# A change to a kernel

A Trainium2 kernel in Tile for eight cores. Each change is traced through the code before it is run; then its result is given, and at the end why.

## The inputs

From the reference program:

~~~python
D_MODEL = 1024
BATCH = 1
SEQ = 256
DEPTH = 2
GRID_W = 64
CTX_LEN = 256
EPS = 1e-6
N_MOD = 9
MIX_W = D_MODEL
POOL_W = MIX_W // 4
GLA_W = MIX_W // 4
ATT_W = MIX_W // 4
FNET_W = MIX_W - POOL_W - GLA_W - ATT_W
POOL_WINDOWS = (2, 4, 8, 16)
POOL_GW = POOL_W // len(POOL_WINDOWS)
GLA_HEADS = 4
GLA_DV = GLA_W // GLA_HEADS
GLA_DK = GLA_DV // 2
GLA_RANK = 16
GLA_TAU = 16.0
GLA_CHUNK = 64
ATT_HD = 64
ATT_QH = ATT_W // ATT_HD
ATT_KVH = 2
ATT_GROUP = ATT_QH // ATT_KVH
ROPE_FREQS = ATT_HD // 4
ROPE_THETA = 10000.0
Q_BLOCK = 128
FNET_HEADS = 4
FNET_HD = FNET_W // FNET_HEADS
D_FF = 2816
PROJ_SIZES = (POOL_W,
              GLA_HEADS * GLA_DK, GLA_HEADS * GLA_DK, GLA_W, GLA_RANK, GLA_RANK, GLA_W,
              ATT_QH * ATT_HD, ATT_KVH * ATT_HD, ATT_KVH * ATT_HD,
              FNET_W)
D_IN = sum(PROJ_SIZES)
kernel_name = 'hybrid_parallel_group_diffusion_block'
_drawn_inputs = setup_float32
def setup_float32(seed: int = 0) -> dict:
    key = jax.random.key(0)
    ks = jax.random.split(key, 24)
    f32 = jnp.float32
    L, D = DEPTH, D_MODEL
    def nrm(k, shape, s):
        return jax.random.normal(k, shape, f32) * s
    return {
        'x': nrm(ks[0], (BATCH, SEQ, D), 1.0),
        'c': nrm(ks[1], (BATCH, D), 1.0),
        'ctx': nrm(ks[2], (BATCH, CTX_LEN, D), 1.0),
        'c_ctx': nrm(ks[3], (D,), 1.0),
        'w_mod': nrm(ks[4], (L, D, N_MOD * D), 0.5 * D ** -0.5),
        'b_mod': nrm(ks[5], (L, N_MOD * D), 0.01),
        'norm_g': 1.0 + nrm(ks[6], (L, 3, D), 0.02),
        'ffn_wg': nrm(ks[7], (L, 2, D, D_FF), D ** -0.5),
        'ffn_wu': nrm(ks[8], (L, 2, D, D_FF), D ** -0.5),
        'ffn_wd': nrm(ks[9], (L, 2, D_FF, D), D_FF ** -0.5),
        'w_in': nrm(ks[10], (L, D, D_IN), D ** -0.5),
        'w_out': nrm(ks[11], (L, MIX_W, D), MIX_W ** -0.5),
        'pool_w': nrm(ks[12], (L, len(POOL_WINDOWS), POOL_GW, POOL_GW), POOL_GW ** -0.5),
        'pool_scale': 1.0 + nrm(ks[13], (L, POOL_W), 0.1),
        'gla_wa': nrm(ks[14], (L, 2, GLA_RANK, GLA_HEADS * GLA_DK), GLA_RANK ** -0.5),
        'gla_ba': nrm(ks[15], (L, 2, GLA_HEADS * GLA_DK), 0.1),
        'gla_norm': 1.0 + nrm(ks[16], (L, GLA_DV), 0.02),
        'att_qnorm': 1.0 + nrm(ks[17], (L, ATT_HD), 0.02),
        'att_knorm': 1.0 + nrm(ks[18], (L, ATT_HD), 0.02),
        'fnet_w': nrm(ks[19], (L, FNET_W, FNET_W), FNET_W ** -0.5),
        'final_norm': 1.0 + nrm(ks[20], (D,), 0.02),
    }
def setup_float32(seed=0):
    import zlib
    import numpy as np
    out = dict(_drawn_inputs(seed))
    spreads = {}
    factors = {'b_mod': 4.073,
     'norm_g': 5.725,
     'pool_scale': 2.929,
     'gla_ba': 8.0,
     'gla_norm': 8.0,
     'att_qnorm': 8.0,
     'att_knorm': 8.0,
     'final_norm': 2.955}
    for name, (base, spread) in spreads.items():
        noise = np.random.default_rng([zlib.crc32(name.encode()), seed]).standard_normal(out[name].shape)
        drawn = base * np.exp(spread * noise) if base else spread * noise
        out[name] = __import__('jax').numpy.asarray(drawn.astype(out[name].dtype))
    for name, factor in factors.items():
        out[name] = (out[name] * factor).astype(out[name].dtype)
    return out
def setup_inputs():
    return {k: jnp.asarray(v).astype(jnp.bfloat16) for k, v in setup_float32(0).items()}
~~~

## The kernel

This version passes the check below. Parts that the changes do not touch are left out, as marked.

~~~python
import heapq
import ml_dtypes
import numpy as np
from concourse import bass, mybir
from concourse.kernels.custom_comms.mesh import tile_mesh_einops_device
BF = mybir.dt.bfloat16
HF = mybir.dt.float16
HS = 64.0
F32 = mybir.dt.float32
I32 = mybir.dt.int32
ACT = mybir.ActivationFunctionType
ALU = mybir.AluOpType
AX = mybir.AxisListType
GROUPS = [list(range(8))]
EPS = 1e-6
EPS_HI = float(np.float32(EPS).astype(ml_dtypes.bfloat16))
EPS_LO = EPS - EPS_HI
ALLC = ("core_a", "core_b", "hbm")
FT = [(0, 128), (128, 128), (256, 96)]
STREAMS = ("C", "L")
def input_shard_spec():
    return {
        "x": (None, ALLC, None),
        "ctx": (None, ALLC, None),
        "ffn_wg": (None, None, None, ALLC),
        "ffn_wu": (None, None, None, ALLC),
        "ffn_wd": (None, None, ALLC, None),
    }
def _constants():
# ... lines 30 to 39 left out
    for w in (2, 4, 8, 16):
        lo = np.clip(n - w // 2, 0, 256)
        hi = np.clip(n + w - w // 2, 0, 256)
        p = ((n[None, :] >= lo[:, None]) & (n[None, :] < hi[:, None])) / (hi - lo)[:, None]
        pools.append((p - np.eye(256)).T)
    out["pool"] = np.stack(pools)
    j = np.arange(128)[:, None]
    i = np.arange(128)[None, :]
    same64, same32 = j // 64 == i // 64, j // 32 == i // 32
    mask = np.zeros((128, 2, 2, 128))
# ... lines 50 to 70 left out
    tot = np.zeros((128, 4))
    tot[:, 0:2] = j // 64 == np.arange(2)[None, :]
    tot[:, 2:4] = j // 64 == 1 - np.arange(2)[None, :]
    out["dec"] = np.concatenate([dec.reshape(128, -1), tot], 1) / 16
    sel = np.zeros((2, 128, 2, 128))
# ... lines 76 to 80 left out
    half[0, :, 0] = half[1, :, 1] = 1.0
    res = {k: np.ascontiguousarray(v.astype(np.float16 if k in ("dec", "sel") else ml_dtypes.bfloat16)) for k, v in out.items()}
    res["half"] = np.ascontiguousarray(half.reshape(256, 2).astype(np.float32))
    return res
def _constants32():
    tok = np.arange(256)
    freqs = 10000.0 ** (-np.arange(16) / 16)
    ang = np.stack([(tok // 64)[:, None] * freqs, (tok % 64)[:, None] * freqs], 1)
    cos, sin = np.cos(ang), np.sin(ang)
    tc_ = np.stack([cos, cos], 2).reshape(256, 64)
# ... lines 91 to 97 left out
def kernel(tc, ins, outs, dbg=None):
# ... lines 99 to 103 left out
    with tc.sbuf_pool(name="cst", bufs=1) as cp, \
# ... lines 105 to 107 left out
        def const(shape, dt, name):
            return cp.tile(shape, dt, name=name)
        def bank(dt=F32, cols=512, parts=128):
            return pp.tile([parts, cols], dt, name="bank", tag="bank", bufs=8)
        def wtile(shape, name, bufs=2, dt=BF):
            return wp.tile(shape, dt, name=name, tag=name, bufs=bufs)
        def act(shape, dt, name, bufs=1):
            return ap.tile(shape, dt, name=name, tag=name, bufs=bufs)
        def dump(name, ap_):
            if dbg is not None:
                dbg(nc, name, ap_)
        stage = const([72, 128], BF, "stage")
# ... lines 120 to 126 left out
        identh = const([128, 128], HF, "identh")
        nc.gpsimd.tensor_copy(identh[:], identb[:])
        wmods = []
        for l, lo, n in ((0, 0, 3), (0, 3072, 6), (1, 0, 3), (1, 3072, 6)):
            wmods.append([l, lo, n, None])
        def wm_tile(k):
            l, lo, n, _ = wmods[k]
            wmods[k][3] = cp.tile([128, 8, n * 128], BF, name=f"wmod{k}", tag=f"wmod{k % 2}", bufs=1)
            return wmods[k][3]
        def wm_src(k):
            l, lo, n, _ = wmods[k]
            return ins["w_mod"][l, :, bass.ds(pid * (n * 128) + lo, n * 128)].rearrange("(c p) n -> p c n", p=128)
# ... lines 139 to 142 left out
        nc.sync.dma_start(out=stage[64:72, :], in_=ins["final_norm"][:].rearrange("(a b) -> a b", b=128))
        last_pe, held = [None], [None]
        def mm(*args, **kw):
            last_pe[0] = nc.tensor.matmul(*args, **kw)
            return last_pe[0]
        def ld(out, in_):
            i = nc.sync.dma_start(out=out, in_=in_)
            if held[0] is not None:
                tc.add_manual_dep(i.ins, held[0].ins.name,
                                  mybir.DependencyInfo(mybir.DependencyClass.Sync, mybir.DependencyReason.DATA), reason="pace")
        def load_wmod(k):
            t, src = wm_tile(k), wm_src(k)
            n = 2 if wmods[k][2] == 3 else 4
            for h in range(n):
                w = 8 // n
                ld(out=t[:, w * h:w * h + w, :], in_=src[:, w * h:w * h + w, :])
                yield
        ffnw = {}
        def load_ffn(l, j):
            g = wtile([128, 8, 352], "wg", 2)
            u = wtile([128, 8, 352], "wu", 2)
            d = wtile([128, 3, 1024], "wd", 2)
            ffnw[l, j] = [g, u, d]
            for t, name in ((g, "ffn_wg"), (u, "ffn_wu")):
                src = ins[name][l, j].rearrange("(c p) n -> p c n", p=128)
                for h in range(2):
                    ld(out=t[:, 4 * h:4 * h + 4, :], in_=src[:, 4 * h:4 * h + 4, :])
                    yield
            ld(out=d[:, 0:2, :], in_=ins["ffn_wd"][l, j, 0:256, :].rearrange("(c p) n -> p c n", p=128))
            yield
            ld(out=d[0:96, 2, :], in_=ins["ffn_wd"][l, j, 256:352, :])
            yield
# ... lines 175 to 177 left out
        c32 = const([128, 256 + 8 + 128], F32, "c32")
        nc.gpsimd.dma_start(out=c32[:], in_=const32[:])
        rope = c32[:, 0:256].rearrange("p (s t d) -> p s t d", s=2, t=2)
        vec = c32[:, 256:264]
# ... lines 182 to 184 left out
        def load_mix(l):
# ... lines 186 to 208 left out
            def cols(dst, lo, n):
                ld(out=dst, in_=w_in[:, bass.ds(lo, n) if not isinstance(lo, int) else slice(lo, lo + n)]
                                  .rearrange("(c p) n -> p c n", p=128))
            cols(wc[:, :, 0:32], 768, 32)
# ... lines 213 to 228 left out
            wo = wtile([128, 1024], "wo")
            nc.gpsimd.memset(wo[32:64, :], 0.0)
            wo2 = wtile([64, 1024], "wo2")
            w_out = ins["w_out"][l]
# ... lines 233 to 246 left out
        def prep_mix(l):
            m = mixw[l]
            gf = act([128, 2, 64], F32, "gf", 1)
            nc.scalar.mul(gf[:, 0, :], m["gq"][:, 0, :], 0.125)
            nc.scalar.mul(gf[:, 1, :], m["gq"][:, 1, :], 1.0)
            tcos = wtile([128, 2, 2, 64], "tcos", dt=F32)
            tsin = wtile([128, 2, 2, 64], "tsin", dt=F32)
            for qk in range(2):
                nc.gpsimd.tensor_tensor(tcos[:, :, qk, :], rope[:, 0], gf[:, qk:qk + 1, :].broadcast_to([128, 2, 64]), op=ALU.mult)
                for hb in range(2):
                    src = gf[:, qk, :].rearrange("p (a b f) -> p a b f", a=2, b=2)[:, :, 1 - hb, :]
                    for t in range(2):
                        dst = tsin[:, t, qk, :].rearrange("p (a b f) -> p a b f", a=2, b=2)[:, :, hb, :]
                        sn = rope[:, 1, t].rearrange("p (a b f) -> p a b f", a=2, b=2)[:, :, hb, :]
                        nc.gpsimd.tensor_tensor(dst, sn, src, op=ALU.mult)
            small = wtile([128, 1], "smallf", dt=F32)
            nc.vector.tensor_copy(small[:], m["smallb"][:])
            m["small"] = small
            gfk = wtile([128, 2, 64], "gfk", dt=F32)
            nc.gpsimd.tensor_copy(gfk[:], gf[:])
            m.update(tcos=tcos, tsin=tsin, gf=gfk)
        def prep_cols(l):
            wc = mixw[l]["wc"]
            nc.gpsimd.tensor_copy(wc[:, :, 96:128], wc[:, :, 64:96])
            nc.gpsimd.tensor_copy(wc[:, :, 160:192], wc[:, :, 128:160])
        def prep_out(l):
            m = mixw[l]
            pt = bank(BF, 1024)
            for k in range(2):
                nc.tensor.transpose(pt[:, 32 * k:32 * k + 32], m["wf"][:, 128 * k:128 * k + 128], identb[0:32, 0:32])
            wft = act([128, 64], BF, "wft", 1)
            nc.vector.tensor_copy(wft[:], pt[:, 0:64])
            yield
            for n in range(2):
                pw = bank()
                for k in range(2):
                    mm(pw[96:128, :], wft[:, 32 * k:32 * k + 32], m["wof"][:, k, 512 * n:512 * n + 512],
                       start=k == 0, stop=k == 1, tile_position=(0, 96))
                nc.vector.tensor_copy(m["wo"][96:128, 512 * n:512 * n + 512], pw[96:128, :])
                yield
# ... lines 287 to 305 left out
        def first_transposes():
            px = bank(BF, 1024)
            for c in range(8):
                nc.tensor.transpose(px[:, 64 * c:64 * c + 64], xrows[:, 128 * c:128 * c + 128], identb[0:64, 0:64])
            for s, name in enumerate(STREAMS):
                x[name] = const([128, 8, 32], F32, "x" + name)
                nc.vector.tensor_copy(x[name][:], px[:, 0:512].rearrange("p (c t) -> p c t", c=8)[:, :, 32 * s:32 * s + 32])
            pn = bank(BF, 1024)
            nc.tensor.transpose(pn[:, 0:72], stage[:, :], identb[0:72, 0:72])
            nc.tensor.transpose(pn[:, 72:144], bst[:, 0, :], identb[0:72, 0:72])
            nc.tensor.transpose(pn[:, 144:216], bst[:, 1, :], identb[0:72, 0:72])
            nc.vector.tensor_copy(gains[:], pn[:, 0:216])
        def bmod(l):
            return gains[:, 72 + 72 * l:144 + 72 * l]
        mod = [const([128, 72, 2], F32, f"mod{l}") for l in range(2)]
        modd = {}
        mine_copy = [None]
        def compute_mod(k):
            l, lo, n, w = wmods[k]
            pm = bank()
            for b in range(n):
                for c in range(8):
                    mm(pm[:, 2 * b:2 * b + 2], w[:, c, 128 * b:128 * b + 128], sc[:, :, c],
                                     start=c == 0, stop=c == 7)
            mine = const([128, 2 * n], F32, f"modmine{k}")
            mine_copy[0] = nc.vector.tensor_copy(mine[:], pm[:, 0:2 * n])
            allm = const([128, 8, 2 * n], F32, f"modall{k}")
            tile_mesh_einops_device(tc, allm[:], mine[:], repeat="R p f -> S p R f", replica_groups=GROUPS, stream="M")
            wmods[k][3] = allm
        def finish_mod(k):
            l, lo, n, allm = wmods[k]
            b0 = lo // 128
            nc.vector.tensor_tensor(mod[l][:, b0:b0 + 8 * n, :], allm[:].rearrange("p r (b s) -> p (r b) s", s=2),
                                    bmod(l)[:, b0:b0 + 8 * n].unsqueeze(2).broadcast_to([128, 8 * n, 2]), op=ALU.add)
        def mods(l, j, s):
            if (l, j, s) not in modd:
                si = STREAMS.index(s)
                m = mod[l]
                a = const([128, 8], F32, f"A{l}{j}{s}")
                nc.vector.scalar_tensor_tensor(a[:], m[:, 24 * j + 8:24 * j + 16, si], 1.0,
                                               gains[:, 16 + 24 * l + 8 * j:24 + 24 * l + 8 * j], op0=ALU.add, op1=ALU.mult)
                sh = const([128, 8], F32, f"S{l}{j}{s}")
                nc.vector.tensor_copy(sh[:], m[:, 24 * j:24 * j + 8, si])
                g = const([128, 8], F32, f"G{l}{j}{s}")
                nc.vector.tensor_scalar(g[:], m[:, 24 * j + 16:24 * j + 24, si], 1.0 if j == 1 else 0.5 * HS, None, op0=ALU.mult)
                modd[l, j, s] = (a, sh, g)
            return modd[l, j, s]
        def bc_t(v8):
            return v8.unsqueeze(2).broadcast_to([128, 8, 32])
        def bc_c(v32):
            return v32.unsqueeze(1).broadcast_to([128, 8, 32])
        def norm_stats(s, T, by_act):
            xs = x[s]
            sq = act([128, 8, 32], BF, "sq" + s)
            nc.scalar.activation(sq[:], xs[:], ACT.Square)
            yield T + 0.4
            ps = bank()
            mm(ps[:, 0:32], ones2[:], epsr[:], start=True, stop=False)
            for c in range(8):
                mm(ps[:, 0:32], onesd[:], sq[:, c, :], start=False, stop=c == 7)
            v = ps[:, 0:32]
            y = act([128, 32], F32, "ny" + s)
            if by_act:
                yield T + 0.8
                nc.scalar.activation(y[:], v, ACT.Ln)
                yield T + 1.1
                nc.scalar.activation(y[:], y[:], ACT.Exp, scale=-0.5)
                yield T + 1.4
            else:
                yield T + 0.8
                h = act([128, 32], I32, "nh" + s)
                nc.vector.tensor_scalar(h[:], v.bitcast(I32), 1, None, op0=ALU.logical_shift_right)
                yield T + 1.0
                nc.vector.tensor_scalar(y[:].bitcast(I32), h[:], -1.0, 1597463007.0, op0=ALU.mult, op1=ALU.add)
                u, q = act([128, 32], F32, "nu" + s), act([128, 32], F32, "nq" + s)
                yield T + 1.2
                nc.vector.tensor_tensor(u[:], y[:], v, op=ALU.mult)
                yield T + 1.45
                nc.vector.tensor_tensor(u[:], u[:], y[:], op=ALU.mult)
                yield T + 1.7
                nc.vector.tensor_scalar(q[:], u[:], 0.375, -1.25, op0=ALU.mult, op1=ALU.add)
                yield T + 1.95
                nc.vector.tensor_tensor(u[:], u[:], q[:], op=ALU.mult)
                yield T + 2.2
                nc.vector.scalar_tensor_tensor(y[:], u[:], 1.875, y[:], op0=ALU.add, op1=ALU.mult)
                yield T + 2.4
            return y
        def bc_t(v8):
            return v8.unsqueeze(2).broadcast_to([128, 8, 32])
        def bc_c(v32):
            return v32.unsqueeze(1).broadcast_to([128, 8, 32])
        full, got, hids = {}, {}, {}
        def gather(s, h):
            full[s] = act([128, 8, 8, 32], HF, "full" + s)
            tile_mesh_einops_device(tc, full[s][:], h[:], repeat="R p c t -> S p c R t", replica_groups=GROUPS, stream=s)
        def norm_gather(s, l, j, T, by_act):
            a, sh, _ = mods(l, j, s)
            xa = act([128, 8, 32], F32, "xa" + s)
            nc.vector.tensor_tensor(xa[:], x[s][:], bc_t(a[:]), op=ALU.mult)
            r = yield from norm_stats(s, T, by_act)
            nc.vector.tensor_tensor(xa[:], xa[:], bc_c(r[:]), op=ALU.mult)
            yield T + (1.8 if by_act else 2.85)
            h = act([128, 8, 32], HF, "h" + s)
            nc.vector.tensor_tensor(h[:], xa[:], bc_t(sh[:]), op=ALU.add)
            dump(f"h{l}{j}{s}", h)
            gather(s, h)
        def scatter(s, gate, mats, T):
            part = act([128, 8, 8, 32], HF, "part" + s)
            n, early = len(mats), 3
            pds = {}
            def products(oc, ks):
                if oc not in pds:
                    pds[oc] = bank()
                for k in ks:
                    lhs, rhs = mats[k]
                    mm(pds[oc][:, 0:256], lhs(oc), rhs, start=k == 0, stop=k == n - 1)
            for oc in range(early):
                products(oc, range(n - 1))
            yield T + 0.131 * (n - 1) * early
            for oc in range(8):
                products(oc, range(n - 1, n) if oc < early else range(n))
                yield T + 0.131 * ((n - 1) * max(early, oc + 1) + oc + 1)
                src = pds[oc][:, 0:256].rearrange("p (s t) -> p s t", s=8)
                if oc % 3:
                    nc.scalar.activation(part[:, oc, :, :], src, ACT.Copy, scale=gate[:, oc:oc + 1])
                else:
                    nc.vector.tensor_scalar(part[:, oc, :, :], src, gate[:, oc:oc + 1], None, op0=ALU.mult)
            got[s] = act([128, 8, 8, 32], HF, "got" + s)
            tile_mesh_einops_device(tc, got[s][:], part[:],
                                    rearrange="R p c S t -> S p R c t", replica_groups=GROUPS, stream=s)
        def reduce_add(s, T):
            ps = bank()
            for r in range(8):
                mm(ps[:, 0:256], identh[:], got[s][:, r, :, :].rearrange("p c t -> p (c t)"), start=r == 0, stop=r == 7)
            yield T + 1.1
            xs = x[s]
            nc.vector.tensor_tensor(xs[:].rearrange("p c t -> p (c t)"), xs[:].rearrange("p c t -> p (c t)"), ps[:, 0:256], op=ALU.add)
            yield T + 1.5
        def ffn(s, l, j, T):
            wg, wu, wd = ffnw[l, j]
            hid, h = act([128, 3, 256], HF, "hid" + s), full[s]
            for f, (lo, m) in enumerate(FT):
                pg = bank()
                for g, w in ((0, wg), (1, wu)):
                    for c in range(8):
                        mm(pg[0:m, 256 * g:256 * g + 256], w[:, c, lo:lo + m], flat(h, c), start=c == 0, stop=c == 7)
                    yield T + 2.3 * f + 1.15 * g + 1.15
                sg = act([128, 256], F32, "sg" + s)
                nc.scalar.activation(sg[0:m, :], pg[0:m, 0:256], ACT.Silu)
                nc.vector.scalar_tensor_tensor(hid[0:m, f, :], sg[0:m, :], 1.0 / HS, pg[0:m, 256:512], op0=ALU.mult, op1=ALU.mult)
            yield T + 7.1
            gate = mods(l, 0 if j == 0 else 2, s)[2]
            yield from scatter(s, gate, [(lambda oc, f=f, m=m: wd[0:m, f, 128 * oc:128 * oc + 128], hid[0:m, f, :])
                                         for f, (lo, m) in enumerate(FT)], T + 7.1)
            yield T + 14.8
            yield from reduce_add(s, T + 14.8)
            dump(f"x{l}{'ac'[j]}{s}", x[s])
        def flat(h, c):
            return h[:, c, :, :].rearrange("p r t -> p (r t)")
        kt_keep, vv_keep = {}, {}
        big = {}
        for k, shp, dt in (("cn", [128, 2, 256], BF), ("sn", [128, 2, 256], BF), ("pool", [128, 2, 256], BF), ("mask", [128, 512], BF),
                           ("dec", [128, 12 * 128 + 4], HF), ("sel", [128, 256], HF), ("half", [128, 2], F32)):
            big[k] = const(shp, dt, "big_" + k)
        def load_big():
            ld(out=big["dec"][:], in_=consts["dec"][:])
            yield
            ld(out=big["mask"][:], in_=consts["mask"][:])
            ld(out=big["sel"][:], in_=consts["sel"][bass.ds(half * 128, 128), :])
            ld(out=big["half"][:], in_=consts["half"][bass.ds(half * 128, 128), :])
            yield
            ld(out=big["cn"][:], in_=consts["cn"][:].rearrange("(t p) n -> p t n", p=128))
            ld(out=big["sn"][:], in_=consts["sn"][:].rearrange("(t p) n -> p t n", p=128))
            ld(out=big["pool"][:], in_=consts["pool"][:].rearrange("h a b -> (h a) b")[bass.ds(head * 256, 256), :]
                              .rearrange("(t p) n -> p t n", p=128))
            yield
        rTs = {s: const([65, 256], HF, "rT" + s) for s in STREAMS}
        for s in STREAMS:
            nc.vector.memset(rTs[s][64:65, :], 1.0)
        ys = {s: const([128, 256], HF, "y" + s) for s in STREAMS}
        for s in STREAMS:
            nc.vector.memset(ys[s][32:64, :], 0.0)
        kz = {s: const([128, 2, 2, 64], HF, "kz" + s) for s in STREAMS}
        for s in STREAMS:
            nc.vector.memset(kz[s][:], 0.0)
        state = const([64, 9, 64], F32, "state")
        nc.vector.memset(state[:, 0, :], 0.0)
        def mix(s, l, with_out, T):
            m = mixw[l]
            wc, wt, h = m["wc"], m["wt"], full[s]
            lat = s == "L"
            def cm(dst, lo, n):
                for c in range(8):
                    mm(dst, wc[:, c, lo:lo + n], flat(h, c), start=c == 0, stop=c == 7)
            p3 = bank()
            cm(p3[0:64, 0:256], 0, 64)
            yield T + 1.32
            rT = rTs[s]
            nc.scalar.copy(rT[0:64, :], p3[0:64, 0:256])
            p2 = bank()
            cm(p2[:, 0:256], 64, 128)
            yield T + 2.52
            pz = bank()
            for t in range(2):
                mm(pz[:, 64 * t:64 * t + 64], rT[:, 128 * t:128 * t + 128], m["wa"][:], start=True, stop=True)
            yield T + 2.64
            ab = act([128, 128], F32, "ab" + s)
            nc.scalar.activation(ab[:], pz[:, 0:128], ACT.Abs)
            if with_out:
                eo = act([64, 256], F32, "eo" + s)[32:64, :]
                nc.gpsimd.tensor_scalar(eo, rT[32:64, :], -43.0, None, op0=ALU.max)
            p4 = bank()
            p4v = p4[:].rearrange("p (t n) -> p t n", t=2)
            for c in range(8):
                mm(p4v[:, 0, :], flat(h, c)[:, 0:128], wt[:, c, :], start=c == 0, stop=c == 7)
            yield T + 3.00
            nc.scalar.activation(ab[:], ab[:], ACT.Exp, scale=-1.0)
            yield T + 3.36
            nc.scalar.activation(ab[:], ab[:], ACT.Ln, bias=1.0)
            qk = act([128, 256], HF, "qk" + s)
            yield T + 3.84
            ls = act([128, 128], HF, "ls" + s)
            nc.vector.scalar_tensor_tensor(ls[:], pz[:, 0:128], 0.0, ab[:], op0=ALU.min, op1=ALU.subtract)
            nc.scalar.activation(qk[:], p2[:, 0:256], ACT.Copy, scale=vec[:, 0:1])
            yield T + 3.90
            for c in range(8):
                mm(p4v[:, 1, :], flat(h, c)[:, 128:256], wt[:, c, :], start=c == 0, stop=c == 7)
            dmat = big["dec"][:, 0:1536].rearrange("p (g l i) -> p g l i", g=4, l=3)
            dtot = big["dec"][:, 1536:1540]
            pe0, pe1 = bank(), bank()
            for lv in range(3 if with_out else 1):
                for g in (2, 3, 0, 1) if with_out else (2, 3):
                    for t in range(2):
                        lt = ls[:, 64 * t + 32 * (g % 2):64 * t + 32 * (g % 2) + 32]
                        rows = slice(32 * g, 32 * g + 32)
                        dst = pe1[rows, 128 * t:128 * t + 128] if lv == 2 else pe0[rows, 256 * lv + 128 * t:256 * lv + 128 * t + 128]
                        mm(dst, lt, dmat[:, g, lv, :], start=True, stop=True, tile_position=(0, 32 * g))
            for dd in range(2):
                for t in range(2):
                    tt = t if dd == 0 else 1 - t
                    mm(pe1[32 * dd:32 * dd + 32, 256 + 2 * tt:258 + 2 * tt], ls[:, 64 * t + 32 * dd:64 * t + 32 * dd + 32],
                       dtot[:, 2 * dd:2 * dd + 2], start=True, stop=True, tile_position=(0, 32 * dd))
            yield T + 5.28
            sq = act([128, 2, 128], F32, "asq" + s)
            nc.scalar.activation(sq[:], p4v[:, :, 0:128], ACT.Square)
            yield T + 5.76
            ss = act([128, 4], F32, "ass" + s)
            nc.vector.tensor_reduce(ss[:], sq[:].rearrange("p t (k d) -> p (t k) d", k=2), axis=AX.X, op=ALU.add)
            vv = act([128, 2, 128], HF, "vv" + s)
            nc.scalar.copy(vv[:], p4v[:, :, 128:256])
            yield T + 6.24
            nc.scalar.activation(ss[:], ss[:], ACT.Ln, bias=eps_ap, scale=1.0 / 64)
            yield T + 6.60
            nc.scalar.activation(ss[:], ss[:], ACT.Exp, scale=-0.5)
            if with_out:
                p1 = bank()
                cm(p1[:, 0:256], 192, 128)
            yield T + 6.96
            e0 = act([128, 256], HF, "e0" + s)
            lo = 0 if with_out else 64
            nc.scalar.activation(e0[lo:128, :], pe0[lo:128, 0:256], ACT.Exp)
            xr = act([128, 2, 2, 64], F32, "axr" + s)
# ... lines 568 to 577 left out
            xf = xr[:].rearrange("p t k d -> p (t k d)")
            if lat:
                t1 = act([128, 256], F32, "t1" + s)
                t2 = act([128, 256], F32, "t2" + s)
                nc.gpsimd.tensor_tensor(t1[:], xf, m["tcos"][:].rearrange("p t k d -> p (t k d)"), op=ALU.mult)
                half_of = lambda a, hb: a.rearrange("p (a b f) -> p a b f", b=2, f=16)[:, :, hb, :]
                sf = m["tsin"][:].rearrange("p t k d -> p (t k d)")
                for hb in range(2):
                    nc.vector.tensor_tensor(half_of(t2[:], hb), half_of(xf, 1 - hb), half_of(sf, hb), op=ALU.mult)
            else:
                nc.vector.tensor_tensor(qkn[:].rearrange("p t k d -> p t (k d)"), xr[:].rearrange("p t k d -> p t (k d)"),
                                        m["gf"][:].rearrange("p k d -> p (k d)").unsqueeze(1).broadcast_to([128, 2, 128]), op=ALU.mult)
# ... lines 590 to 603 left out
            yield T + 8.64
            if lat:
                nc.vector.tensor_tensor(qkn[:].rearrange("p t k d -> p (t k d)"), t1[:], t2[:], op=ALU.add)
            yield T + 8.88
            pkvm = bank()
            kvv = pkvm[0:64, 0:256].rearrange("p (c v) -> p c v", c=4)
            for dd in range(2):
                for c in range(4):
                    slot = c if dd == 0 else 3 - c
                    mm(kvv[32 * dd:32 * dd + 32, slot, :], z[:, c // 2, c % 2, 32 * dd:32 * dd + 32],
                       vv[:, c // 2, 64:128], start=True, stop=True, tile_position=(0, 32 * dd))
# ... lines 615 to 625 left out
            qkT = act([64, 384], HF, "qkT" + s)
            nq = 384 if with_out else 256
            nc.scalar.copy(qkT[:, 0:nq], pq[0:64, 0:nq])
            kt_keep[s], vv_keep[s] = qkT, vv
            base = 0 if s == "C" else 4
            def state_step(c):
                nc.vector.scalar_tensor_tensor(state[:, base + c + 1, :], state[:, base + c, :], dec[:, c:c + 1], kvv[:, c, :],
                                               op0=ALU.mult, op1=ALU.add)
# ... lines 634 to 642 left out
            yield T + 9.60
            nc.vector.scalar_tensor_tensor(qs[0][:], e2[0:64, :], 1e16, qk[0:64, :], op0=ALU.min, op1=ALU.mult)
            pg = bank()
            for t in range(2):
                mm(pg[:, 96 * t:96 * t + 96], un[:, 128 * t:128 * t + 128], m["bd"][:], start=True, stop=True)
            state_step(1)
            nc.vector.scalar_tensor_tensor(ks[0][:], e2[64:128, :], 1e16, qk[64:128, :], op0=ALU.min, op1=ALU.mult)
            yield T + 10.08
            srcs = ["L", "C"] if lat else ["C"]
            nk = 256 * len(srcs)
            psc = bank()
# ... lines 654 to 659 left out
            nm = act([128, 1], F32, "nm" + s)
            nc.vector.tensor_reduce(nm[:], psc[:, 0:nk], axis=AX.X, op=ALU.max, negate=True)
            state_step(3)
            yield T + 11.04
            nc.vector.tensor_tensor(qs[1][:], e1[0:64, :], qk[0:64, :], op=ALU.mult)
            nc.vector.tensor_tensor(ks[1][:], e1[64:128, :], qk[64:128, :], op=ALU.mult)
            nc.gpsimd.tensor_tensor(q0[:], e0[0:64, :], qk[0:64, :], op=ALU.mult)
            pr = act([128, 512], HF, "pr" + s)
            den = act([128, 1], F32, "den" + s)
# ... lines 669 to 685 left out
            for t in range(2):
                mm(py[96:128, 0:256], gg[:, t, 32:64], big["cn"][:, t, :], start=t == 0, stop=False, tile_position=(0, 96))
                mm(py[96:128, 0:256], gg[:, t, 64:96], big["sn"][:, t, :], start=False, stop=t == 1, tile_position=(0, 96))
            yield T + 11.76
            amask = big["mask"][:].rearrange("p (d l i) -> p d l i", d=2, l=2)
            def mask(dd):
                a = act([128, 2, 2, 128], HF, f"am{dd}" + s)
                nc.vector.tensor_tensor(a[:], am[dd][:].rearrange("p (l t i) -> p l t i", l=2, t=2),
                                        amask[:, dd].unsqueeze(2).broadcast_to([128, 2, 2, 128]), op=ALU.mult)
                am[dd] = a
            mask(0)
            nc.scalar.activation(eo, eo, ACT.Exp, scale=-1.0)
            nc.scalar.activation(eo, eo, ACT.Ln, bias=1.0)
            yield T + 12.24
            nc.vector.reciprocal(den[:], den[:])
            dg = act([128, 128], HF, "dg" + s)
            nc.vector.tensor_scalar(dg[:], identh[:], den[:], None, op0=ALU.mult)
            yield T + 12.48
            mask(1)
            nc.scalar.activation(eo, eo, ACT.Exp, scale=-1.0)
            nc.gpsimd.tensor_tensor(eo, eo, rT[32:64, :], op=ALU.mult)
            ppt = bank()
            for k in range(nk // 128):
                mm(ppt[:, 128 * k:128 * k + 128], pr[:, 128 * k:128 * k + 128], dg[:], start=True, stop=True)
            yield T + 13.08
            prT = act([128, 512], HF, "prT" + s)
            nc.scalar.copy(prT[:, 0:nk], ppt[:, 0:nk])
            po = bank()
            for t in range(2):
                dst = po[0:64, 128 * t:128 * t + 128]
                for c in (2 * t, 2 * t + 1):
                    mm(po[0:64, 64 * c:64 * c + 64], sb[:, c, :], q0[:, 64 * c:64 * c + 64], start=c == 2 * t, stop=False,
                       skip_group_check=True)
                n = 0
                for dd in range(2):
                    for lv in range(2):
                        n += 1
                        mm(dst, vv[:, t, 64:128], am[dd][:, lv, t, :], start=False, stop=n == 4, skip_group_check=True)
            y = ys[s]
            nc.vector.tensor_scalar(y[64:128, :], py[64:128, 0:256], m["small"][64:128, 0:1], None, op0=ALU.mult)
            yield T + 13.80
            pat = bank()
            for k in range(nk // 128):
                mm(pat[0:64, 0:128], vv_keep[srcs[k // 2]][:, k % 2, 0:64],
                   prT[:, 128 * k:128 * k + 128], start=k == 0, stop=k == nk // 128 - 1)
            osq = act([64, 256], BF, "osq" + s)
            nc.scalar.activation(osq[:], po[0:64, 0:256], ACT.Square)
            yield T + 14.28
            pss = bank()
            mm(pss[0:32, 0:256], ones64[:], osq[:], start=True, stop=True)
            y2 = act([64, 2, 128], HF, "y2" + s)
            nc.vector.tensor_tensor(y2[:], pat[0:64, 0:128].unsqueeze(1).broadcast_to([64, 2, 128]),
                                    big["half"][0:64, :].unsqueeze(2).broadcast_to([64, 2, 128]), op=ALU.mult)
            yield T + 14.64
            rs = act([32, 256], F32, "rs" + s)
            nc.scalar.activation(rs[:], pss[0:32, 0:256], ACT.Ln, bias=eps_ap[0:32])
            og = act([32, 256], F32, "og" + s)
            nc.vector.tensor_tensor(og[:], po[0:32, 0:256], eo, op=ALU.mult)
            yield T + 15.0
            nc.scalar.activation(rs[:], rs[:], ACT.Exp, scale=-0.5)
            yield T + 15.4
            nc.vector.scalar_tensor_tensor(y[0:32, :], rs[:], m["small"][0:32, 0:1], og[:], op0=ALU.mult, op1=ALU.mult)
            dump(f"y{l}{s}", y)
            yield T + 16.32
            wo, wo2 = m["wo"], m["wo2"]
            yield from scatter(s, mods(l, 1, s)[2], [(lambda oc: wo2[:, 128 * oc:128 * oc + 128], y2[:].rearrange("p q t -> p (q t)")),
                                                     (lambda oc: wo[:, 128 * oc:128 * oc + 128], y[:])], T + 16.3)
            yield T + 22.3
            yield from reduce_add(s, T + 22.3)
            dump(f"x{l}b{s}", x[s])
        FFN, MIX, LAG = 22.4, 28.5, 11.2
        def table(T, name):
            yield T
            nc.scalar.preload_act_table_set(name)
        def stream(s):
            lat = s == "L"
            T = 22.0 + (LAG if lat else 0.0)
            yield T
            for l in range(2):
                yield from ffn(s, l, 0, T)
                T += FFN
                yield from norm_gather(s, l, 1, T - 6.0, lat)
                yield T
                if l == 1 and not lat:
                    yield from mix(s, l, False, T)
                    return
                yield from mix(s, l, True, T)
                T += MIX + (0.0 if lat else 1.3)
                yield from norm_gather(s, l, 2, T - 4.8, not lat or l == 1)
                yield T
                yield from ffn(s, l, 1, T)
                T += FFN
                if l == 0:
                    yield from norm_gather(s, 1, 0, T - 6.0, False)
                    yield T
            xa = act([128, 8, 32], F32, "xaL")
            nc.vector.tensor_tensor(xa[:], x[s][:], bc_t(final_g), op=ALU.mult)
            r = yield from norm_stats(s, T, True)
            nc.vector.tensor_tensor(xa[:], xa[:], bc_c(r[:]), op=ALU.mult)
            rows = act([32, 1024], BF, "rows")
            for n in range(2):
                pf = bank(parts=32)
                for c in range(4):
                    nc.tensor.transpose(pf[:, 128 * c:128 * c + 128], xa[:, 4 * n + c, :], ident32)
                if n == 0:
                    nc.vector.tensor_copy(rows[:, 0:512], pf[:])
                else:
                    nc.scalar.copy(rows[:, 512:1024], pf[:])
            allrows = cp.tile([32, 8, 1024], BF, name="allrows", tag="wmod1", bufs=1)
            tile_mesh_einops_device(tc, allrows[:], rows[:], repeat="R p f -> S p R f", replica_groups=GROUPS, stream="L")
            nc.sync.dma_start(out=outs[0][0].rearrange("(r p) f -> p r f", p=32), in_=allrows[:])
        def chain(*gens):
            for g in gens:
                yield from g
        def take(g, n):
            for _ in range(n):
                yield next(g, None)
        def loads():
            mix0 = load_mix(0)
            pieces = chain(load_wmod(1), take(mix0, 7), load_big(), mix0, load_ffn(0, 1), load_wmod(2), load_wmod(3),
                           load_ffn(1, 0), load_mix(1), load_ffn(1, 1))
            for T, n in ((22.3, 4), (26.6, 5), (35.4, 5), (47.0, 6), (57.0, 7), (67.5, 3), (76.5, 4), (87.5, 4), (98.0, 4),
                         (109.5, 5), (119.5, 9)):
                for k in range(n):
                    yield T + 0.9 * k
                    held[0] = last_pe[0]
                    next(pieces, None)
            for _ in pieces:
                pass
        def side():
            yield 33.0
            compute_mod(1)
            yield 35.0
            prep_mix(0)
            yield 37.8
            finish_mod(1)
            yield 40.0
            prep_cols(0)
            yield 52.3
            p = prep_out(0)
            for t in (52.9, 54.0, 56.0):
                next(p)
                yield t
            yield 80.0
            compute_mod(2)
            yield 81.5
            compute_mod(3)
            yield 88.0
            finish_mod(2)
            finish_mod(3)
            yield 104.5
            prep_mix(1)
            yield 109.0
            prep_cols(1)
            yield 124.0
            p = prep_out(1)
            for t in (125.0, 126.0, 128.0):
                next(p)
                yield t
        ET = mybir.EngineType
        with tc.manual_schedule(engines={ET.PE, ET.Activation, ET.DVE, ET.SP}):
            compute_mod(0)
            held[0] = mine_copy[0]
            for _ in first_ffn:
                pass
            first_transposes()
            pre = {}
            for s in STREAMS:
                gen = norm_stats(s, 0.0, False)
                while True:
                    try:
                        next(gen)
                    except StopIteration as e:
                        r = e.value
                        break
                xn = act([128, 8, 32], F32, "xa" + s)
                nc.vector.tensor_tensor(xn[:], x[s][:], bc_c(r[:]), op=ALU.mult)
                pre[s] = xn
            finish_mod(0)
            for s in STREAMS:
                a, sh, _ = mods(0, 0, s)
                nc.vector.tensor_tensor(pre[s][:], pre[s][:], bc_t(a[:]), op=ALU.mult)
                h = act([128, 8, 32], HF, "h" + s)
                nc.vector.tensor_tensor(h[:], pre[s][:], bc_t(sh[:]), op=ALU.add)
                gather(s, h)
            warm = bank()
            for _ in range(26):
                mm(warm[:], identh[:], big_warm[:], start=True, stop=True)
            todo, n = [], 0
            gens = [stream("C"), stream("L"), loads(), side(), table(41.0, "natural_log_exp_and_others"),
                    table(72.0, "silu_and_others"), table(114.0, "natural_log_exp_and_others"),
                    table(156.0, "silu_and_others"), table(165.5, "natural_log_exp_and_others")]
            for g in gens:
                heapq.heappush(todo, (next(g), n, g))
                n += 1
            while todo:
                t, k, g = heapq.heappop(todo)
                t2 = next(g, None)
                if t2 is not None:
                    heapq.heappush(todo, (t2, k, g))
~~~

## The check

Each version is built for the chip and then run in the instruction-level simulator with its race detector on. The run must end, and the outputs must be finite and agree with the reference within bounds. A version can fail by a data race, a semaphore race, a deadlock, NaN or inf, wrong values, a read of memory that it has not written, or a refusal by the build. The simulator fills memory that was never written with NaN and refuses most reads of bytes that still belong to an earlier tile. Tile gives a tile its slot at its first write; tiles of one tag take their slots in the order in which the code first writes them, while other ready work may be reordered; a deadlock over slots is found when the kernel is built.

## Change 1, to the kernel above

~~~diff
--- before.py
+++ after.py
@@ -350,6 +350,10 @@
                 nc.vector.tensor_scalar(g[:], m[:, 24 * j + 16:24 * j + 24, si], 1.0 if j == 1 else 0.5 * HS, None, op0=ALU.mult)
                 modd[l, j, s] = (a, sh, g)
             return modd[l, j, s]
+        def all_mods(l, js):
+            for j in js:
+                for s in STREAMS:
+                    mods(l, j, s)
         def bc_t(v8):
             return v8.unsqueeze(2).broadcast_to([128, 8, 32])
         def bc_c(v32):
@@ -457,8 +461,9 @@
             gate = mods(l, 0 if j == 0 else 2, s)[2]
             yield from scatter(s, gate, [(lambda oc, f=f, m=m: wd[0:m, f, 128 * oc:128 * oc + 128], hid[0:m, f, :])
                                          for f, (lo, m) in enumerate(FT)], T + 7.1)
-            yield T + 14.8
-            yield from reduce_add(s, T + 14.8)
+            R = T + (12.0 if (s, l, j) == ("L", 1, 0) else 13.4)
+            yield R
+            yield from reduce_add(s, R)
             dump(f"x{l}{'ac'[j]}{s}", x[s])
         def flat(h, c):
             return h[:, c, :, :].rearrange("p r t -> p (r t)")
@@ -513,7 +518,7 @@
             nc.scalar.activation(ab[:], pz[:, 0:128], ACT.Abs)
             if with_out:
                 eo = act([64, 256], F32, "eo" + s)[32:64, :]
-                nc.gpsimd.tensor_scalar(eo, rT[32:64, :], -43.0, None, op0=ALU.max)
+                nc.gpsimd.tensor_scalar(eo, rT[32:64, :], 3e4, -43.0, op0=ALU.min, op1=ALU.max)
             p4 = bank()
             p4v = p4[:].rearrange("p (t n) -> p t n", t=2)
             for c in range(8):
@@ -753,7 +758,7 @@
             yield T + 22.3
             yield from reduce_add(s, T + 22.3)
             dump(f"x{l}b{s}", x[s])
-        FFN, MIX, LAG = 22.4, 28.5, 11.2
+        FFN, MIX, LAG = 21.6, 28.5, 10.8
         def table(T, name):
             yield T
             nc.scalar.preload_act_table_set(name)
@@ -764,19 +769,19 @@
             for l in range(2):
                 yield from ffn(s, l, 0, T)
                 T += FFN
-                yield from norm_gather(s, l, 1, T - 6.0, lat)
+                yield from norm_gather(s, l, 1, T - 6.65, lat)
                 yield T
                 if l == 1 and not lat:
                     yield from mix(s, l, False, T)
                     return
                 yield from mix(s, l, True, T)
-                T += MIX + (0.0 if lat else 1.3)
+                T += MIX
                 yield from norm_gather(s, l, 2, T - 4.8, not lat or l == 1)
                 yield T
                 yield from ffn(s, l, 1, T)
                 T += FFN
                 if l == 0:
-                    yield from norm_gather(s, 1, 0, T - 6.0, False)
+                    yield from norm_gather(s, 1, 0, T - 6.65, False)
                     yield T
             xa = act([128, 8, 32], F32, "xaL")
             nc.vector.tensor_tensor(xa[:], x[s][:], bc_t(final_g), op=ALU.mult)
@@ -804,8 +809,8 @@
             mix0 = load_mix(0)
             pieces = chain(load_wmod(1), take(mix0, 7), load_big(), mix0, load_ffn(0, 1), load_wmod(2), load_wmod(3),
                            load_ffn(1, 0), load_mix(1), load_ffn(1, 1))
-            for T, n in ((22.3, 4), (26.6, 5), (35.4, 5), (47.0, 6), (57.0, 7), (67.5, 3), (76.5, 4), (87.5, 4), (98.0, 4),
-                         (109.5, 5), (119.5, 9)):
+            for T, n in ((22.3, 4), (26.6, 5), (34.8, 5), (45.2, 4), (52.5, 10), (66.0, 4), (76.0, 4), (85.0, 5), (95.5, 5),
+                         (106.0, 5), (118.3, 9)):
                 for k in range(n):
                     yield T + 0.9 * k
                     held[0] = last_pe[0]
@@ -817,29 +822,31 @@
             compute_mod(1)
             yield 35.0
             prep_mix(0)
-            yield 37.8
+            yield 36.6
             finish_mod(1)
-            yield 40.0
+            all_mods(0, (1, 2))
+            yield 39.5
             prep_cols(0)
-            yield 52.3
+            yield 57.0
             p = prep_out(0)
-            for t in (52.9, 54.0, 56.0):
+            for t in (58.2, 59.4, 61.0):
                 next(p)
                 yield t
-            yield 80.0
+            yield 76.0
             compute_mod(2)
-            yield 81.5
+            yield 78.0
             compute_mod(3)
-            yield 88.0
+            yield 86.0
             finish_mod(2)
             finish_mod(3)
-            yield 104.5
+            all_mods(1, (0, 1, 2))
+            yield 100.0
             prep_mix(1)
-            yield 109.0
+            yield 103.0
             prep_cols(1)
-            yield 124.0
+            yield 114.9
             p = prep_out(1)
-            for t in (125.0, 126.0, 128.0):
+            for t in (115.0, 115.1, 115.2):
                 next(p)
                 yield t
         ET = mybir.EngineType
@@ -872,9 +879,9 @@
             for _ in range(26):
                 mm(warm[:], identh[:], big_warm[:], start=True, stop=True)
             todo, n = [], 0
-            gens = [stream("C"), stream("L"), loads(), side(), table(41.0, "natural_log_exp_and_others"),
-                    table(72.0, "silu_and_others"), table(114.0, "natural_log_exp_and_others"),
-                    table(156.0, "silu_and_others"), table(165.5, "natural_log_exp_and_others")]
+            gens = [stream("C"), stream("L"), loads(), side(), table(40.3, "natural_log_exp_and_others"),
+                    table(72.0, "silu_and_others"), table(112.5, "natural_log_exp_and_others"),
+                    table(154.0, "silu_and_others"), table(162.0, "natural_log_exp_and_others")]
             for g in gens:
                 heapq.heappush(todo, (next(g), n, g))
                 n += 1
~~~

### Trace

1. The hunks, in order.
 - `all_mods(l, js)`: a helper that calls `mods` for each j and both streams. It creates const tiles A, S and G ([128, 8] F32) and writes them on DVE.
 - `ffn`: the reduce point becomes `R = T + 13.4`, or T + 12.0 for ("L", 1, 0), instead of T + 14.8. It touches the trace position of `reduce_add`, one bank, `got` and `x`.
 - `mix`: the GpSimd clamp of `eo` gains a min with 3e4.
 - `FFN, LAG` become 21.6 and 10.8.
 - `stream`: norm times T - 6.65, and the 1.3 for C goes.
 - `loads`: new piece times and counts (sum 60, was 56); tags wg, wu, wd, wmod0, wmod1 and the mix tags.
 - `side`: new times, and two `all_mods` calls.
 - `table`: new preload times.

2. `all_mods` and its sources. `all_mods(0, (1, 2))` follows `finish_mod(1)`, which writes `mod[0][:, 24:72]` (lo 3072, so b0 = 24, plus 48). j = 1 and 2 read columns 24 to 71. `all_mods(1, (0, 1, 2))` follows `finish_mod(2)` (0:24) and `finish_mod(3)` (24:72). Each read is covered. `modd` caches, so later calls return the same tiles. New tiles are only A12C, S12C and G12C, 32 B each per partition, written and never read; G11C was already written and unread before. Growth is small.

3. Does any `mods` call come before its `finish_mod` in the trace? The heap pops by time. Stream C starts at 22.0; its scatter ends at 22 + 7.1 + 0.131·24 = 32.24, R = 35.4, and `reduce_add` yields 36.5 and 36.9. `norm_gather("C", 0, 1)` therefore enters at 36.9, and `yield 36.6` puts `finish_mod(1)` before it. For layer 1: C runs ffn(0,1) at 22 + 21.6 + 28.5 = 72.1, R = 85.5, so `mods(1, 0, "C")` is asked for at 87.0, after `yield 86.0`. Margins are 0.3 and 1.0, and trace order is what counts here, not clock time. Closed.

4. The early R values. R must follow the scatter that produces `got[s]`: the scatter's last yield is T + 10.24, and the smallest R is T + 12.0. `reduce_add` reads `got[s]` after it is rebound. If the exchange is still running, the matmuls wait on a dependency that Tile records; being earlier in the trace changes only the stall.

5. The clamp. `nc.gpsimd.tensor_scalar(eo, rT[32:64, :], 3e4, -43.0, op0=ALU.min, op1=ALU.max)` reads and writes SBUF, with both operands on partitions 32–63; PSUM, which the Trainium skill's GPSIMD page bars, is not involved. Values below 3e4 are unchanged; above it `Exp` with scale -1 gives 0 either way, and the final product still uses `rT`. The result is the same.

6. Loads: is any weight used before its piece is emitted? Let M be the number of pieces in `load_mix`, which is partly left out. Ends of pieces: wmod1 4, mix0 part 11, big 14, mix0 7+M, ffn(0,1) 13+M, wmod2 15+M, wmod3 19+M, ffn(1,0) 25+M, mix1 25+2M, ffn(1,1) 31+2M. New cumulative counts: 4, 9, 14, 18, 28, 32, 36, 41, 46, 51, 60.
 - `compute_mod(2)` at 76.0: on a tie loads (number 2) pop before side (3), so 33 are out; 78.0 has 35. wmod3 needs M ≤ 16; the old code had 34 at 81.5, so needed M ≤ 15. This is looser.
 - `prep_mix(0)` at 35.0 has 10, was 9. `prep_cols(0)` at 39.5 has 14, as before.
 - `prep_out(1)` at 114.9 has 51, so M ≤ 13; the old one had 53 at 124.0, so M ≤ 14.
 - The new group of 4 after 14 fits M = 11, where mix0 ends at 18 and mix1 at 47, but the deciding lines are left out, so M is not settled.
 - `prep_mix(1)` and `prep_cols(1)` have 46 where they had 42. mix("C", 1) starts at 115.3 with 51, where the old one started with 47.

7. One place in step 6 is later relative to its use: mix0 pieces 19 and 20 come at T + 8.9 and T + 9.8 of mix("C", 0) (T = 43.6), formerly T + 6.2 and T + 7.1. It matters only if M > 11 and such a piece carries something read between T + 6.2 and T + 9.8, such as `bd`. The printed lines do not show it; a residual uncertainty, no finding.

8. `prep_out(0)` is now at 57.0. Its parts run at 57.0, 58.2 and 59.4; the third writes `m["wo"][96:128, 512:1024]`. The scatter of mix("C", 0) starts after `yield T + 16.32` = 59.92. All of `wo` is written before that first read. For layer 1 the parts run at 114.9, 115.0 and 115.1, and mix("L", 1) scatters near 142.

9. Reused slots. wg/wu/wd have two slots: (1,0) starts at piece 20+M (31 for M = 11, at 67.8), and its slot's last user, ffn("L", 0, 0), ends its products near 43. (1,1) starts at piece 26+2M (48, at 106.9), after ffn("L", 0, 1), which began at 82.9 and finished products at 93.1. `load_wmod(3)` takes tag wmod1 near 60, after `compute_mod(1)` at 33. Every wait points backwards in the trace.

10. Banks: eight slots, all first written by PE in trace order, so more than eight open at once could deadlock, if the reads that free a slot depend on the waiting write or on PE work behind it. L mix is at 54.4, C mix at 43.6.
 - At 58.2: C holds `po`, `pss`; L holds `p2`, `pz`, `p4`; `pw` makes 6.
 - At 59.92: L holds `p4`, `pe0`, `pe1`; C opens 3; total 6. `p1` comes at 61.0, when C's scatter is down to one.
 - At 65.9 C's `reduce_add` takes one at L + 11.5, where L has three, the two in `am` and `py`. Formerly the same reduce came at L + 11.1, so the overlap is no worse.
 - `compute_mod(2)` and (3) open and close one bank within a segment.
 No count reaches nine, though some mix lines are left out.

11. Cross-stream values and tables. L reads `kt_keep["C"]` and state slot 4 about ten units after C writes them (offset 10.8 in both layers), and C's next overwrite comes after 115, after L's reads near 65. Tables: last Silu of L at 39.7 before 40.3; 111.4 before 112.5; 161.5 before 162.0. The last Exp near 69.4 precedes 72.0, and 150.9 precedes 154.0. Each preload falls between phases.

12. Weighing: no fault is established. The riskiest new access is the read of `mod[0]` for stream C at 36.9, closed by `yield 36.6` before `finish_mod(1)`; next is `wo`, closed by the third `next(p)` at 59.4. The unseen piece count of `load_mix` and the hidden bank lifetimes leave some doubt. The forecast is that the version passes.

Verdict before the run: it passes the check (chance of passing: 86 in 100).

### Result

The version passed the check.

## Why change 1 passed

A near version read memory that it had not written, or went out of bounds:

~~~text
concourse.bass_interp.WorkerFailure: Worker process crashed during simulation: 1 (exit code 1), 3 (exit code 1), 5 (exit code 1), 6 (exit code 1), 8 (exit code 1)
Worker 1 raised RuntimeError: Attempt to read data for sbuf tensor mod0_148 (id: 23) accessed memory that's uninitialized
(The other workers' errors are in this exception's `raised`, and on stderr.)
~~~

From that version to this one:

~~~diff
--- before.py
+++ after.py
@@ -823,12 +823,12 @@
             yield 35.0
             prep_mix(0)
-            yield 37.2
+            yield 36.6
             finish_mod(1)
             all_mods(0, (1, 2))
             yield 39.5
             prep_cols(0)
-            yield 58.0
+            yield 57.0
             p = prep_out(0)
-            for t in (59.5, 61.0, 63.0):
+            for t in (58.2, 59.4, 61.0):
                 next(p)
                 yield t
~~~

The tightest place is the first read of `mod[0][:, 24:48]` for stream C. C starts at 22.0, so `R = T + 13.4` gives 35.4, and `reduce_add` yields at 36.5 and 36.9. When 36.9 is popped, `norm_gather` calls `mods(0, 1, "C")` at once, which reads `m[:, 24 * j + 8:24 * j + 16, si]` unless `modd` already holds its tiles. Those columns are written only by `finish_mod(1)` (lo 3072, so from column 24). `yield 36.6` puts that write into the trace 0.3 before that call. `all_mods(0, (1, 2))`, directly after `finish_mod(1)`, then makes the read and fills `modd`, so Tile records a read after a write and the read waits; the call at 36.9 only fetches the cached tiles.

In the near version `yield 37.2` came after 36.9. The read was traced first, with no earlier writer to wait for, and the simulator reported `mod0_148` as uninitialized. The message names no instruction, but it names `mod0`, and by the printed times `mods(0, 1, "C")` at 36.9 is the only printed read of `mod[0]` traced before its columns are written; `all_mods` came too late there to fill `modd`. The deciding rule, that dependencies follow the order of the traced accesses, comes from the language's model and is confirmed by the message. The kernel before the change was protected by the later reduce: C entered at 38.3, after `yield 37.8`.

The same hunk also moves `prep_out(0)`. At 61.0 its third part would have been traced after the scatter's read of `wo` column 512 at 60.948. No message shows this; that run stopped on `mod0_148`.

On a chip. No chip run of this version is shown, and a pass in the simulator leaves that open.

The trace in hindsight. The forecast was right. Step 3 decided it: it computed C's entry at 36.9 against `yield 36.6`, and the near version's 37.2 fails by exactly that comparison. Step 8 closed the second risk, `wo`, with the third part at 59.4 before the first `wo` products at 60.293. The margins 0.3 and 1.0, the cumulative loads up to 60 and the preload margins recount as written. One detail of step 12 is false: it places the read of `mod[0]` for stream C at 36.9, but in this version `all_mods(0, (1, 2))` makes that read at 36.6, right after `finish_mod(1)`, and the call at 36.9 finds its tiles in `modd`, as step 2 says of later calls. The order it relies on, `finish_mod(1)` before C's entry, is right. Steps 6 and 7 rested on the left-out piece count M of `load_mix`, and step 10 on bank lifetimes partly left out. The pass settles that neither harms this version in the simulator, but it does not give M.

To carry over. When a change moves the trace times of generators merged through a heap, recompute the pop time of each reader's first access and compare it with the pop time of the write it needs, because Tile makes a read wait only for writes traced before it.
